# A change to a kernel

A Trainium2 kernel in Tile. Each change is traced through the code before it is run; then its result is given, and at the end why.

## The inputs

From the reference program:

~~~python
D_MODEL = 1024
BATCH = 1
SEQ = 1024
DEPTH = 2
N_MIXERS = 2
N_DIFF = (DEPTH + 1) // 2
N_GLA = DEPTH // 2
DIFF_HEADS = 8
DIFF_HEAD_DIM = 64
DIFF_V_DIM = 2 * DIFF_HEAD_DIM
DIFF_WIDTH = DIFF_HEADS * 2 * DIFF_HEAD_DIM
ROPE_THETA = 10000.0
Q_BLOCK = 128
LAMBDA_INIT_STD = 0.1
GLA_HEADS = 4
GLA_KEY_DIM = D_MODEL // 2
GLA_VAL_DIM = D_MODEL
GLA_DK = GLA_KEY_DIM // GLA_HEADS
GLA_DV = GLA_VAL_DIM // GLA_HEADS
GLA_GATE_RANK = 16
GLA_GATE_TEMP = 16.0
GLA_CHUNK = 64
D_FF = 2816
CONV_WIDTH = 3
NORM_EPS = 1e-6
kernel_name = 'hybrid_diffattn_gla_convffn'
_drawn_inputs = setup_inputs
def setup_inputs(seed: int = 0) -> dict:
    key = jax.random.key(seed)
    ks = jax.random.split(key, 20)
    f32 = jnp.float32
    def w(k, shape, fan_in):
        return jax.random.normal(k, shape, f32) * (fan_in ** -0.5)
    def gain(k, shape):
        return 1.0 + 0.01 * jax.random.normal(k, shape, f32)
    return {
        'x': jax.random.normal(ks[0], (BATCH, SEQ, D_MODEL), f32),
        'norm_mix': gain(ks[1], (DEPTH, D_MODEL)),
        'norm_ffn': gain(ks[2], (DEPTH, D_MODEL)),
        'norm_final': gain(ks[3], (D_MODEL,)),
        'diff_w_qkv': w(ks[4], (N_DIFF, D_MODEL, 3 * DIFF_WIDTH), D_MODEL),
        'diff_w_o': w(ks[5], (N_DIFF, DIFF_WIDTH, D_MODEL), DIFF_WIDTH),
        'diff_lambda': LAMBDA_INIT_STD * jax.random.normal(ks[6], (N_DIFF, 4, DIFF_HEAD_DIM), f32),
        'diff_subln': gain(ks[7], (N_DIFF, DIFF_V_DIM)),
        'gla_w_in': w(ks[8], (N_GLA, D_MODEL, 2 * GLA_KEY_DIM + 2 * GLA_VAL_DIM), D_MODEL),
        'gla_w_a1': w(ks[9], (N_GLA, D_MODEL, GLA_GATE_RANK), D_MODEL),
        'gla_w_a2': w(ks[10], (N_GLA, GLA_GATE_RANK, GLA_KEY_DIM), GLA_GATE_RANK),
        'gla_b_a': 0.1 * jax.random.normal(ks[11], (N_GLA, GLA_KEY_DIM), f32),
        'gla_norm': gain(ks[12], (N_GLA, GLA_DV)),
        'gla_w_o': w(ks[13], (N_GLA, GLA_VAL_DIM, D_MODEL), GLA_VAL_DIM),
        'ffn_w_up': w(ks[14], (DEPTH, D_MODEL, 2 * D_FF), D_MODEL),
        'ffn_conv_w': w(ks[15], (DEPTH, CONV_WIDTH, 2 * D_FF), CONV_WIDTH),
        'ffn_conv_b': 0.01 * jax.random.normal(ks[16], (DEPTH, 2 * D_FF), f32),
        'ffn_w_down': w(ks[17], (DEPTH, D_FF, D_MODEL), D_FF),
    }
def setup_inputs(seed=0):
    import zlib
    import numpy as np
    out = dict(_drawn_inputs(seed))
    spreads = {}
    factors = {'norm_mix': 3.114,
     'norm_ffn': 5.679,
     'norm_final': 35.906,
     'diff_subln': 5.497,
     'gla_norm': 64.0,
     'ffn_conv_b': 5.743,
     'gla_b_a': 2.875}
    for name, (base, spread) in spreads.items():
        noise = np.random.default_rng([zlib.crc32(name.encode()), seed]).standard_normal(out[name].shape)
        drawn = base * np.exp(spread * noise) if base else spread * noise
        out[name] = __import__('jax').numpy.asarray(drawn.astype(out[name].dtype))
    for name, factor in factors.items():
        out[name] = (out[name] * factor).astype(out[name].dtype)
    return out
~~~

## The kernel

This version passes the check below.

~~~python
import math
from contextlib import ExitStack
import numpy as np
import concourse.bass as bass
import concourse.tile as tile
from concourse import mybir
from concourse._compat import with_exitstack
F32 = mybir.dt.float32
F32R = mybir.dt.float32r
I32 = mybir.dt.int32
AF = mybir.ActivationFunctionType
ALU = mybir.AluOpType
PSUM = bass.MemoryType.PSUM
DRAM = bass.MemoryType.DRAM
P = 128
D = 1024
T = 1024
NT = T // P
KT = D // P
EPS = 1e-6
HEADS = 8
ROPE_THETA = 10000.0
LAMBDA_INIT = 0.8 - 0.6 * math.exp(-0.3 * 0)
NEG = -1.0e30
GH = 4
DK = 128
DV = 256
CH = 128
NCH = T // CH
LEVELS = (64, 32, 16, 8, 4, 2, 1)
FF = 2816
NF = FF // P
GROUP = 2
LAST = 4
UNITS = (1, 1, 1, 0, 1, 1, 1, 1)
@with_exitstack
def trunk(ctx, tc, x, norm_mix, norm_ffn, norm_final, wqk, wv, w_o, lam_in, subln,
          gqk, gv, gr, ga1, ga2, gba, gnorm, g_o, wup, conv, wdn,
          cos_t, sin_t, causal, lvl_mask, ident_in, out):
    nc = tc.nc
    const = ctx.enter_context(tc.tile_pool(name="const", bufs=1))
    wpool = ctx.enter_context(tc.tile_pool(name="wpool", bufs=2))
    small = ctx.enter_context(tc.tile_pool(name="small", bufs=4))
    slots = ctx.enter_context(tc.tile_pool(name="slots", bufs=1))
    psb = ctx.enter_context(tc.tile_pool(name="psb", bufs=2, space=PSUM))
    psm = ctx.enter_context(tc.tile_pool(name="psm", bufs=3, space=PSUM))
    dram = ctx.enter_context(tc.tile_pool(name="dram", bufs=1, space=DRAM))
    ident = const.tile([P, P], F32, name="ident")
    nc.sync.dma_start(ident, ident_in)
    ones_f = const.tile([P, P], F32, name="ones_f")
    nc.vector.memset(ones_f, 1.0)
    ones = const.tile([P, P], F32R, name="ones")
    nc.vector.tensor_copy(ones, ones_f)
    mhalf = const.tile([P, 1], F32, name="mhalf")
    nc.vector.memset(mhalf, -0.5)
    XH = const.tile([P, NT, KT, P], F32R, name="XH")
    XL = const.tile([P, NT, KT, P], F32R, name="XL")
    o_scr = dram.tile([2 * HEADS, P, T], F32, name="o_scr")
    h_scr = dram.tile([NT, P, D], F32, name="h_scr")
    def f32(ap):
        return ap.bitcast(F32)
    def slot(i, name, dt=F32, shape=None):
        return slots.tile(shape or [P, 1024], dt, name=name, tag=f"s{i}")
    class Ring:
        def __init__(self, ids, dt=F32):
            self.ids, self.n, self.dt = ids, 0, dt
        def __call__(self, name, shape=None, dt=None):
            i = self.ids[self.n % len(self.ids)]
            self.n += 1
            return slot(i, name, dt or self.dt, shape)
    def mm_ps(name):
        return psm.tile([P, 512], F32, name=name, tag="mm")
    def big_ps(name):
        return psb.tile([P, 1024], F32, name=name, tag="big")
    last_load = []
    def staged(src):
        st = wpool.tile([P, 1024], F32, name="st", tag="st", bufs=3)
        last_load.append(nc.sync.dma_start(st, src))
        return st
    def load_w(src, eng_lo=None):
        st = staged(src)
        hi, lo = (wpool.tile([P, 1024], F32R, name="w" + z, tag="w" + z, bufs=2) for z in "hl")
        nc.scalar.copy(hi, st)
        (eng_lo or nc.gpsimd).tensor_tensor(lo, st, f32(hi), op=ALU.subtract)
        return hi, lo
    def load_split(src, ih, il, name, eng_lo=None):
        st = staged(src)
        h, lo = slot(ih, name + "h", F32R), slot(il, name + "l", F32R)
        nc.scalar.copy(h, st)
        (eng_lo or nc.gpsimd).tensor_tensor(lo, st, f32(h), op=ALU.subtract)
        return h, lo
    def mm3(ps, ah, al, bh, bl, first, last):
        nc.tensor.matmul(ps, lhsT=ah, rhs=bh, start=first, stop=False)
        nc.tensor.matmul(ps, lhsT=ah, rhs=bl, start=False, stop=False)
        nc.tensor.matmul(ps, lhsT=al, rhs=bh, start=False, stop=last)
    def project_T(ps, w, hf):
        wh, wl = (z.rearrange("p (k c) -> p k c", k=KT) for z in w)
        pv = ps.rearrange("p (a b) -> p a b", a=4)
        tt = slice(4 * hf, 4 * hf + 4)
        for k in range(KT):
            mm3(pv, wh[:, k, :], wl[:, k, :], XH[:, tt, k, :], XL[:, tt, k, :],
                k == 0, k == KT - 1)
    def project_tok(ps, w2, t):
        for k in range(KT):
            wh, wl = (z.rearrange("p (k c) -> p k c", k=4) for z in w2[k // 4])
            mm3(ps, XH[:, t, k, :], XL[:, t, k, :], wh[:, k % 4, :], wl[:, k % 4, :],
                k == 0, k == KT - 1)
    def half(hf):
        return slice(512 * hf, 512 * hf + 512)
    def load_gain(src):
        return staged(src.broadcast_to([P, D]))
    def norm_scale(src, hn, gain, eng=None):
        ss = small.tile([P, 1], F32, name="ss")
        nc.scalar.activation(hn, src, AF.Square, accum_out=ss)
        ms = small.tile([P, 1], F32, name="ms")
        nc.vector.tensor_scalar(ms, ss, 1.0 / D, EPS, op0=ALU.mult, op1=ALU.add)
        rs = small.tile([P, 1], F32, name="rs")
        nc.gpsimd.tensor_tensor(rs, ms, mhalf, op=ALU.pow)
        (eng or nc.vector).scalar_tensor_tensor(hn, src, rs, gain, op0=ALU.mult, op1=ALU.mult)
        return hn
    def norm_to_X(hn, t):
        for g in range(2):
            pt = mm_ps("pt")
            for j in range(4):
                k = 4 * g + j
                nc.tensor.transpose(pt[:, j * P:(j + 1) * P], hn[:, k * P:(k + 1) * P], ident)
            pv = pt.rearrange("p (a b) -> p a b", a=4)
            dst = (slice(None), t, slice(4 * g, 4 * g + 4), slice(None))
            nc.scalar.copy(XH[dst], pv)
            nc.vector.tensor_tensor(XL[dst], pv, f32(XH[dst]), op=ALU.subtract)
    waiting = []
    def flush():
        while waiting:
            norm_to_X(*waiting.pop(0))
    def split_rows(src, i):
        hl = slot(i, "hl", F32R, [P, 2, 512])
        nc.vector.tensor_copy(hl[:, 0, :], src)
        nc.vector.tensor_tensor(hl[:, 1, :], src, f32(hl[:, 0, :]), op=ALU.subtract)
        return hl
    def rstd_rows(hl, y, tmp, n):
        ss = mm_ps("ssp")
        nc.tensor.matmul(ss, lhsT=ones, rhs=hl[:, 0, :], start=True, stop=False)
        nc.tensor.matmul(ss, lhsT=ones, rhs=hl[:, 1, :], start=False, stop=True)
        nc.vector.tensor_scalar(tmp, ss, 1.0 / n, EPS, op0=ALU.mult, op1=ALU.add)
        nc.scalar.activation(y, tmp, AF.Ln)
        nc.scalar.activation(y, y, AF.Exp, scale=-0.5)
        nc.vector.scalar_tensor_tensor(tmp, tmp, -0.5, y, op0=ALU.mult, op1=ALU.mult)
        nc.vector.tensor_tensor(tmp, tmp, y, op=ALU.mult)
        nc.vector.scalar_tensor_tensor(y, tmp, 1.5, y, op0=ALU.add, op1=ALU.mult)
    def accumulate_tile(res, t, pairs, res_src=None):
        old = res[t]
        if old is None:
            old = staged(res_src(t))
            res[t] = slot(t, f"res{t}")
        for dh in range(2):
            ps = mm_ps("pacc")
            for n, ((gh, gl), (wh, wl)) in enumerate(pairs):
                tok = slice(t * P, (t + 1) * P)
                mm3(ps, gh[:, tok], gl[:, tok], wh[:, half(dh)], wl[:, half(dh)],
                    n == 0, n == len(pairs) - 1)
            nc.vector.tensor_tensor(res[t][:, half(dh)], ps, old[:, half(dh)], op=ALU.add)
    HN = ([15, 22], [15, 16])
    G_SLOTS = ({0: (8, 9), 1: (10, 12), 2: (22, 25), 3: (11, 24), 4: (8, 9), 5: (10, 12), 6: (13, 26), 7: (20, 21)},
               {0: (8, 9), 1: (26, 10), 2: (18, 19), 3: (20, 21), 4: (8, 9), 5: (26, 10), 6: (24, 25), 7: (22, 23)})
    W_SLOTS = ({2: (14, 15), 3: (16, 17), 4: (18, 19), 5: (23, 14)},
               {2: (14, 15), 3: (16, 17), 4: (11, 12), 5: (13, 14)})
    class OutProjection:
        def __init__(self, layer, w_out, base, res_src):
            self.hn, self.slots, self.w_slots = Ring(HN[layer]), G_SLOTS[layer], W_SLOTS[layer]
            self.w_out, self.base, self.res_src = w_out, base, res_src
            self.res, self.g, self.pairs = [None] * NT, {}, {}
        def put(self, k, cols, y):
            if k not in self.g:
                ih, il = self.slots[k]
                self.g[k] = slot(ih, "gh", F32R), slot(il, "gl", F32R)
            gh, gl = self.g[k]
            nc.scalar.copy(gh[:, cols], y)
            nc.vector.tensor_tensor(gl[:, cols], y, f32(gh[:, cols]), op=ALU.subtract)
        def prepare(self, ks):
            for k in ks:
                g = self.g.get(k) or load_split(o_scr[self.base + k], *self.slots[k], "g", nc.vector)
                w = load_split(self.w_out[k], *self.w_slots[k], "w", nc.vector if k % 2 else None) if k in self.w_slots else load_w(self.w_out[k])
                self.pairs[k] = g, w
        def first_units(self):
            def begin():
                with tc.issue_after(last_load[-1].ins):
                    for t in range(NT if self.base == 0 else 6):
                        self.res[t] = slot(t, f"res{t}")
                        nc.sync.dma_start(self.res[t], self.res_src(t))
                self.prepare((0, 1))
            return ([begin]
                    + [lambda t=t: accumulate_tile(self.res, t, [self.pairs[0], self.pairs[1]], self.res_src)
                       for t in range(NT)])
        def rest(self, gain_src):
            self.prepare((2, 3))
            for t in range(NT):
                accumulate_tile(self.res, t, [self.pairs[2], self.pairs[3]])
            self.prepare((4, 6, 7, 5))
            gain = load_gain(gain_src)
            for t in range(NT):
                accumulate_tile(self.res, t, [self.pairs[k] for k in (4, 6, 7, 5)])
                flush()
                waiting.append((norm_scale(self.res[t], self.hn("hn"), gain), t))
    def ffn(layer, res, gain_src, after):
        cv = const.tile([P, 2 * NF, 4], F32, name="cv", tag="cv")
        nc.sync.dma_start(cv, conv[layer])
        u_ring = Ring(([25, 11, 24], [18, 19, 20])[layer])
        rest = [i for i in range(8, 27) if i not in u_ring.ids]
        gh_ring, gl_ring, wd_ring = Ring(rest[:4], F32R), Ring(rest[4:8], F32R), Ring(rest[8:])
        def up_tile(f, u):
            w = load_w(wup[layer, f])
            ps = big_ps("ps_u")
            for hf in range(2):
                project_T(ps[:, half(hf)], w, hf)
                flush()
            nc.scalar.activation(u, ps, AF.Identity, bias=cv[:, f, 3:4], scale=cv[:, f, 2:3])
            nc.vector.scalar_tensor_tensor(u[:, 1:], ps[:, :T - 1], cv[:, f, 1:2], u[:, 1:],
                                           op0=ALU.mult, op1=ALU.add)
            nc.vector.scalar_tensor_tensor(u[:, 2:], ps[:, :T - 2], cv[:, f, 0:1], u[:, 2:],
                                           op0=ALU.mult, op1=ALU.add)
        def gated(f):
            a, b = u_ring("a"), u_ring("b")
            up_tile(f, a)
            up_tile(NF + f, b)
            nc.scalar.activation(a, a, AF.Silu)
            nc.vector.tensor_tensor(a, a, b, op=ALU.mult)
            gh, gl = gh_ring("gh"), gl_ring("gl")
            nc.scalar.copy(gh, a)
            nc.gpsimd.tensor_tensor(gl, a, f32(gh), op=ALU.subtract)
            w = load_split(wdn[layer, f], *(wd_ring.ids[(wd_ring.n + i) % 8] for i in range(2)), "wd")
            wd_ring.n += 2
            return (gh, gl), w
        ready, left = [], NF
        for f in range(NF):
            ready.append(gated(f))
            if len(ready) == GROUP + 1 and left > LAST:
                for t in range(NT):
                    accumulate_tile(res, t, ready[:GROUP])
                ready = ready[GROUP:]
                left -= GROUP
        gain = load_gain(gain_src)
        for t in range(NT):
            accumulate_tile(res, t, ready)
            flush()
            after(t, norm_scale(res[t], u_ring("hn"), gain))
    temps = Ring([8, 10])
    def rope_stack_units(h, st):
        roped, vt = [temps("qr"), temps("kr")], temps("vt")
        sh = slot(12, "sh")
        QL = slot(9 + 2 * (h % 2), "ql", F32R)
        QH = [slot(4 * (h % 2) + m, f"qh{m}", F32R) for m in range(2)]
        KS = [slot(4 * (h % 2) + 2 + m, f"ks{m}", F32R) for m in range(2)]
        vh, vl = (slot(18 + i, "v" + "hl"[i], F32R) for i in range(2))
        st[h] = QH, QL, KS, vh, vl
        W = {}
        lo, up = slice(0, 64), slice(64, 128)
        def rope(s, hf):
            ps = mm_ps("psq")
            project_T(ps, W[s], hf)
            cols = half(hf)
            nc.vector.stream_shuffle(sh[:, cols], ps, [(i + 16) % 32 for i in range(32)])
            r = roped[s][:, cols]
            nc.vector.tensor_tensor(r, ps, st["cos"][:, cols], op=ALU.mult)
            nc.gpsimd.tensor_tensor(sh[:, cols], sh[:, cols], st["sin"][:, cols], op=ALU.mult)
            nc.gpsimd.tensor_tensor(r, r, sh[:, cols], op=ALU.add)
        def dma(dst, src):
            nc.sync.dma_start(f32(dst), f32(src))
        def stack_q():
            nc.scalar.copy(QH[0], roped[0])
            nc.gpsimd.tensor_tensor(QL, roped[0], f32(QH[0]), op=ALU.subtract)
            dma(QH[1][up], QH[0][up])
            dma(QH[1][lo], QH[0][up])
            dma(QH[0][up], QH[0][lo])
        def stack_k():
            kl = slot(12, "kl", F32R)
            nc.scalar.copy(KS[0], roped[1])
            nc.gpsimd.tensor_tensor(kl, roped[1], f32(KS[0]), op=ALU.subtract)
            dma(KS[1][up], KS[0][up])
            dma(KS[1][lo], kl[up])
            dma(KS[0][up], kl[lo])
        def value(hf):
            ps = mm_ps("psv")
            project_T(ps, W[2], hf)
            nc.scalar.copy(vt[:, half(hf)], ps)
        def value_T():
            for g in range(2):
                ps = mm_ps("psw")
                for j in range(4):
                    nc.tensor.transpose(ps[:, j * P:(j + 1) * P], vt[:, (4 * g + j) * P:(4 * g + j + 1) * P], ident)
                nc.scalar.copy(vh[:, half(g)], ps)
                nc.vector.tensor_tensor(vl[:, half(g)], ps, f32(vh[:, half(g)]), op=ALU.subtract)
        def load(s):
            W[s] = load_w((wqk[2 * h], wqk[2 * h + 1], wv[h])[s], nc.vector if h == 0 else None)
        return [lambda: (load(0), rope(0, 0)), lambda: rope(0, 1),
                lambda: (load(1), rope(1, 0), stack_q()), lambda: rope(1, 1),
                lambda: (load(2), value(0), stack_k()), lambda: value(1), value_T]
    def attention_consts(st):
        nc.scalar.preload_act_table_set("natural_log_exp_and_others")
        for name, i, src in (("cos", 20, cos_t), ("sin", 21, sin_t), ("mask", 22, causal)):
            st[name] = slot(i, name)
            nc.sync.dma_start(st[name], src)
        sub = const.tile([P, 1], F32, name="sub")
        nc.sync.dma_start(sub, subln)
        nc.vector.tensor_scalar(sub, sub, 1.0 - LAMBDA_INIT, None, op0=ALU.mult)
        lv = slot(23, "lv")[:, :256].rearrange("p (a b) -> p a b", a=4)
        nc.sync.dma_start(lv, lam_in.broadcast_to([P, 256]).rearrange("p (a b) -> p a b", a=4))
        lp = slot(24, "lp")[:, :64]
        ls = const.tile([P, 2], F32, name="ls")
        lam = const.tile([P, 1], F32, name="lam")
        for i in range(2):
            nc.vector.tensor_tensor(lp, lv[:, 2 * i, :], lv[:, 2 * i + 1, :], op=ALU.mult)
            nc.vector.tensor_reduce(ls[:, i:i + 1], lp, axis=mybir.AxisListType.X, op=ALU.add)
        nc.scalar.activation(ls, ls, AF.Exp)
        nc.vector.tensor_tensor(lam, ls[:, 0:1], ls[:, 1:2], op=ALU.subtract)
        nc.vector.tensor_scalar(lam, lam, LAMBDA_INIT, None, op0=ALU.add)
        st["sub"], st["lam"] = sub, lam
    def attention(st, proj, value_T):
        p1_ring, p2_ring = Ring([23, 24]), Ring([25])
        a_ring = Ring([14, 15, 16, 17], F32R)
        def scores(h, i):
            w = (i + 1) * P
            QH, QL, KS, _, _ = st[h]
            qt = slice(i * P, (i + 1) * P)
            rc = small.tile([P, 2], F32, name="rc")
            sums = small.tile([P, 2], F32, name="sums")
            p = []
            for m in range(2):
                rows = slice(64 * m, 64 * m + 64)
                s_ps = big_ps("s_ps")
                for c in range(0, w, 512):
                    n = min(512, w - c)
                    nc.tensor.matmul(s_ps[:, c:c + n], lhsT=QH[m][:, qt], rhs=KS[m][:, c:c + n],
                                     start=True, stop=False)
                    nc.tensor.matmul(s_ps[:, c:c + n], lhsT=QL[rows, qt], rhs=KS[m][rows, c:c + n],
                                     start=False, stop=True)
                pm = (p1_ring, p2_ring)[m](f"p{m}")
                nmax = small.tile([P, 1], F32, name="nmax")
                nc.vector.tensor_tensor_reduce(
                    out=pm[:, :w], in0=s_ps[:, :w], in1=st["mask"][:, T - w:], scale=-0.125,
                    scalar=3.0e38, op0=ALU.add, op1=ALU.min, accum_out=nmax)
                nc.scalar.activation(pm[:, :w], pm[:, :w], AF.Exp, bias=nmax, scale=-1.0,
                                     accum_out=sums[:, m:m + 1])
                p.append(pm)
            nc.vector.reciprocal(rc, sums)
            p1, p2 = p
            nc.vector.tensor_scalar(p2[:, :w], p2[:, :w], rc[:, 1:2], st["lam"], op0=ALU.mult, op1=ALU.mult)
            nc.vector.scalar_tensor_tensor(p1[:, :w], p1[:, :w], rc[:, 0:1], p2[:, :w],
                                           op0=ALU.mult, op1=ALU.subtract)
            return p1
        aT = {}
        def transposes(h, i, a):
            g, b = divmod(i, 2)
            if b == 0:
                aT[h, g] = [[a_ring("a" + z, [P, 4, 256]) for z in "hl"] for _ in range(g // 2 + 1)]
            for j0 in range(0, i + 1, 4):
                n = min(4, i + 1 - j0)
                pt = mm_ps("pta")
                for j in range(j0, j0 + n):
                    nc.tensor.transpose(pt[:, (j - j0) * P:(j - j0 + 1) * P], a[:, j * P:(j + 1) * P], ident)
                pv = pt.rearrange("p (a b) -> p a b", a=4)[:, :n, :]
                ah, al = (z[:, :n, b * P:(b + 1) * P] for z in aT[h, g][j0 // 4])
                nc.scalar.copy(ah, pv)
                nc.vector.tensor_tensor(al, pv, f32(ah), op=ALU.subtract)
        oT = {}
        def values(h, g):
            if g % 2 == 0:
                oT[h] = psm.tile([P, 512], F32, name="oT", tag="acc", bufs=1)
            o = oT[h][:, (g % 2) * 256:(g % 2) * 256 + 256]
            vh, vl = st[h][3:]
            nj = 2 * g + 2
            for j in range(nj):
                ah, al = aT[h, g][j // 4]
                q0 = P if j == nj - 1 else 0
                js = slice(j * P, (j + 1) * P)
                mm3(o[:, q0:], vh[:, js], vl[:, js], ah[:, j % 4, q0:], al[:, j % 4, q0:],
                    j == 0, j == nj - 1)
            if g % 2 == 1:
                finish(h, g // 2)
        def finish(h, hf):
            o = oT[h]
            a = slot(13, "sq", F32, [P, 2, 512])
            nc.scalar.activation(a[:, 0, :], o, AF.Square)
            hl = split_rows(a[:, 0, :], 26)
            def rest():
                y = a[:, 1, :]
                rstd_rows(hl, y, a[:, 0, :], P)
                nc.vector.scalar_tensor_tensor(y, o, st["sub"], y, op0=ALU.mult, op1=ALU.mult)
                if h == HEADS - 1:
                    proj.put(h, half(hf), y)
                else:
                    nc.sync.dma_start(o_scr[h, :, half(hf)], y)
            later.append(rest)
        pend, later = [], []
        def drain():
            while pend:
                h, i, a = pend.pop(0)
                transposes(h, i, a)
                if i % 2 == 1:
                    values(h, i // 2)
        for h in range(HEADS):
            units = rope_stack_units(h + 1, st) if h + 1 < HEADS else proj.first_units()
            next_v = units.pop() if h + 1 < HEADS else None
            for i in range(NT):
                a = scores(h, i)
                for _ in range(UNITS[i] if h + 1 < HEADS else 1):
                    if units:
                        units.pop(0)()
                while later:
                    later.pop(0)()
                drain()
                if i == 0 and value_T is not None:
                    value_T()
                pend.append((h, i, a))
            if h + 1 == HEADS:
                drain()
            for u in units:
                u()
                while later:
                    later.pop(0)()
            value_T = next_v
    def gla(proj):
        masks = slot(23, "masks", I32, [P, len(LEVELS), P])
        st0 = wpool.tile([P, 1024], F32, name="st", tag="st", bufs=3).bitcast(I32)
        mv = st0[:, :len(LEVELS) * P].rearrange("p (a b) -> p a b", a=len(LEVELS))
        nc.sync.dma_start(mv, lvl_mask)
        nc.gpsimd.tensor_copy(masks, mv)
        gn = const.tile([P, 2], F32, name="gn")
        nc.sync.dma_start(gn, gnorm)
        ba = const.tile([P, GH], F32, name="ba")
        nc.sync.dma_start(ba, gba)
        a2s = wpool.tile([P, 1024], F32, name="st", tag="st", bufs=3)[0:32, :GH * DK]
        for i in range(2):
            nc.sync.dma_start(a2s[16 * i:16 * i + 16], ga2)
        a2 = slot(25, "a2")[0:32, :GH * DK]
        nc.vector.tensor_copy(a2, a2s)
        z1 = slot(22, "z1")
        q, k, b, vs, sr, fac = {}, {}, {}, {}, {}, {}
        d_ring = Ring([8, 9, 10, 11])
        def gates():
            st = wpool.tile([P, 1024], F32, name="st", tag="st", bufs=3)
            a1f = st[:, :KT * 16].rearrange("p (k c) -> p k c", k=KT)
            nc.sync.dma_start(a1f, ga1)
            a1 = wpool.tile([P, 1024], F32R, name="wh", tag="wh", bufs=2).rearrange("p (k c) -> p k c", k=KT)
            nc.vector.memset(f32(a1[:, :, 32:]), 0.0)
            nc.vector.tensor_copy(a1[:, :, 0:16], a1f)
            nc.vector.tensor_tensor(a1[:, :, 16:32], a1f, f32(a1[:, :, 0:16]), op=ALU.subtract)
            for hf in range(2):
                ps = mm_ps("psz")
                pv = ps.rearrange("p (a b) -> p a b", a=4)
                tt = slice(4 * hf, 4 * hf + 4)
                for kk in range(KT):
                    nc.tensor.matmul(pv, lhsT=a1[:, kk, :], rhs=XH[:, tt, kk, :], start=kk == 0, stop=False)
                    nc.tensor.matmul(pv, lhsT=a1[:, kk, :], rhs=XL[:, tt, kk, :], start=False, stop=kk == KT - 1)
                nc.scalar.copy(z1[0:32, half(hf)], ps[0:32])
        def qk_units(hd):
            q[hd], k[hd] = slot(2 * (hd % 2), "q"), slot(2 * (hd % 2) + 1, "k")
            W = {}
            def unit(s, hf):
                if hf == 0:
                    W[s] = load_w(gqk[2 * hd + s])
                ps = mm_ps("psq")
                project_T(ps, W[s], hf)
                if s == 0:
                    nc.scalar.mul(q[hd][:, half(hf)], ps, DK ** -0.5)
                else:
                    nc.scalar.copy(k[hd][:, half(hf)], ps)
                flush()
            return [lambda s=s, hf=hf: unit(s, hf) for s in range(2) for hf in range(2)]
        def r_units(hd):
            sr[hd] = [slot(6 + e, "r") for e in range(2)]
            W = {}
            def unit(e, hf):
                if hf == 0:
                    W[e] = load_w(gr[2 * hd + e])
                ps = mm_ps("psr")
                project_T(ps, W[e], hf)
                last = nc.scalar.activation(sr[hd][e][:, half(hf)], ps, AF.Silu)
                if e == 1 and hf == 1:
                    with tc.issue_after(getattr(last, "ins", last)):
                        nc.scalar.preload_act_table_set("natural_log_exp_and_others")
            return [lambda e=e, hf=hf: unit(e, hf) for e in range(2) for hf in range(2)]
        def v_units(hd):
            vs[hd] = [[slot(14 + 2 * i + hf, "v" + "hl"[i], F32R, [P, 4, DV]) for hf in range(2)] for i in range(2)]
            W = []
            def unit(t):
                if t == 0:
                    W.extend(load_w(gv[2 * hd + i]) for i in range(2))
                ps = mm_ps("psv")
                project_tok(ps[:, :DV], W, t)
                vh, vl = (z[t // 4][:, t % 4, :] for z in vs[hd])
                nc.scalar.copy(vh, ps[:, :DV])
                nc.vector.tensor_tensor(vl, ps[:, :DV], f32(vh), op=ALU.subtract)
            return [lambda t=t: unit(t) for t in range(NT)]
        def decay(hd):
            b[hd] = slot(4 + hd % 2, "b")
            bb, e = b[hd], slot(12, "e")
            for hf in range(2):
                ps = mm_ps("psg")
                nc.tensor.matmul(ps, lhsT=a2[:, hd * DK:(hd + 1) * DK], rhs=z1[0:32, half(hf)], start=True, stop=True)
                nc.scalar.activation(e[:, half(hf)], ps, AF.Abs, bias=ba[:, hd:hd + 1])
                nc.vector.tensor_scalar(bb[:, half(hf)], ps, ba[:, hd:hd + 1], 0.0, op0=ALU.add, op1=ALU.min)
            nc.scalar.activation(e, e, AF.Exp, scale=-1.0)
            nc.scalar.activation(e, e, AF.Ln, bias=1.0)
            nc.gpsimd.tensor_tensor(e, bb, e, op=ALU.subtract)
            for c in range(0, T, CH):
                nc.vector.tensor_tensor_scan(bb[:, c:c + CH], ones_f, e[:, c:c + CH], 0.0,
                                             op0=ALU.mult, op1=ALU.add)
        def chunk(z, c):
            return z[:, c * P:(c + 1) * P]
        def level_units(hd):
            acc = slot(24, "acc")
            av = acc.rearrange("p (c i) -> p c i", c=NCH)
            qq, kk, bb = q[hd], k[hd], b[hd]
            def diagonal():
                ps = big_ps("psl")
                for c in range(NCH):
                    nc.tensor.matmul(chunk(ps, c), lhsT=chunk(kk, c), rhs=chunk(qq, c), start=True, stop=True)
                nc.vector.tensor_tensor(av, ps.rearrange("p (c i) -> p c i", c=NCH),
                                        ident[:, None, :].broadcast_to([P, NCH, P]), op=ALU.mult)
            def prepare(m):
                d = d_ring("d")
                def blocks(z):
                    return z.rearrange("p (n w) -> p n w", w=2 * m)
                bv, dv = blocks(bb), blocks(d)
                mid = bv[:, :, m - 1:m].broadcast_to([P, T // (2 * m), m])
                nc.vector.tensor_tensor(dv[:, :, :m], mid, bv[:, :, :m], op=ALU.subtract)
                nc.vector.tensor_tensor(dv[:, :, m:], bv[:, :, m:], mid, op=ALU.subtract)
                nc.scalar.activation(d, d, AF.Exp, scale=1.0 / 16)
                nc.gpsimd.tensor_tensor(dv[:, :, :m], dv[:, :, :m], blocks(kk)[:, :, :m], op=ALU.mult)
                nc.gpsimd.tensor_tensor(dv[:, :, m:], dv[:, :, m:], blocks(qq)[:, :, m:], op=ALU.mult)
                return d
            def put(n, d):
                ps = big_ps("psl")
                for c in range(NCH):
                    nc.tensor.matmul(chunk(ps, c), lhsT=chunk(d, c), rhs=chunk(d, c), start=True, stop=True)
                nc.vector.copy_predicated(av, masks[:, n:n + 1, :].broadcast_to([P, NCH, P]),
                                          ps.rearrange("p (c i) -> p c i", c=NCH))
            return av, diagonal, prepare, put
        def across(hd):
            bv = b[hd].rearrange("p (c w) -> p c w", c=NCH)
            tot = bv[:, :, CH - 1:CH]
            fac[hd] = small.tile([P, NCH, 1], F32, name="fac", tag="fac", bufs=2)
            nc.scalar.activation(fac[hd], tot, AF.Exp, scale=1.0 / 16)
            kd, qd = d_ring("kd"), d_ring("qd")
            kv = kd.rearrange("p (c w) -> p c w", c=NCH)
            nc.vector.tensor_tensor(kv, tot.broadcast_to([P, NCH, CH]), bv, op=ALU.subtract)
            nc.scalar.activation(kd, kd, AF.Exp, scale=1.0 / 16)
            nc.scalar.activation(qd, b[hd], AF.Exp, scale=1.0 / 16)
            nc.gpsimd.tensor_tensor(k[hd], kd, k[hd], op=ALU.mult)
            nc.vector.tensor_tensor(q[hd], qd, q[hd], op=ALU.mult)
        def inside(hd, av):
            EH, EL = (slot(18 + i, "e" + "hl"[i], F32R, [P, 4, 2, P]) for i in range(2))
            O = slot(20, "odd", F32R, [P, 2, 4, P])
            for src, hi, lo in ((av[:, 0::2, :], EH[:, :, 0, :], EL[:, :, 0, :]),
                                (av[:, 1::2, :], O[:, 0], O[:, 1])):
                nc.scalar.copy(hi, src)
                nc.gpsimd.tensor_tensor(lo, src, f32(hi), op=ALU.subtract)
            return EH, EL, O
        def cross(hd, A):
            EH, EL, _ = A
            ps = mm_ps("psx")
            for B in range(4):
                nc.tensor.matmul(ps[:, B * P:(B + 1) * P], lhsT=chunk(k[hd], 2 * B), rhs=chunk(q[hd], 2 * B + 1),
                                 start=True, stop=True)
            pv = ps.rearrange("p (c i) -> p c i", c=4)
            nc.scalar.copy(EH[:, :, 1, :], pv)
            nc.vector.tensor_tensor(EL[:, :, 1, :], pv, f32(EH[:, :, 1, :]), op=ALU.subtract)
            for z, own, other in ((k[hd], 0, 1), (q[hd], 1, 0)):
                zv = z.rearrange("p (n c w) -> p n c w", n=4, c=2)[:, :, own, :]
                f = fac[hd].rearrange("p (n c) w -> p n c w", c=2)[:, :, other, :]
                nc.vector.tensor_tensor(zv, zv, f.broadcast_to([P, 4, P]), op=ALU.mult)
        def key_T(hd):
            kT = [d_ring("kt", None, F32R) for _ in range(2)]
            for c0, n in ((0, 4), (4, 2)):
                ps = mm_ps("psk")
                for c in range(n):
                    nc.tensor.transpose(chunk(ps, c), chunk(k[hd], c0 + c), ident)
                cols = slice(c0 * P, (c0 + n) * P)
                nc.scalar.copy(kT[0][:, cols], ps[:, :n * P])
                nc.vector.tensor_tensor(kT[1][:, cols], ps[:, :n * P], f32(kT[0][:, cols]), op=ALU.subtract)
            return kT
        def state(hd, B, kT, S):
            ps = mm_ps("pss")
            vh, vl = vs[hd]
            for i in range(2):
                c = 2 * B + i
                mm3(ps[:, :DV], chunk(kT[0], c), chunk(kT[1], c), vh[c // 4][:, c % 4, :], vl[c // 4][:, c % 4, :],
                    i == 0, i == 1)
            if B == 0:
                nc.vector.tensor_copy(S[:, 0, :], ps[:, :DV])
            else:
                f = small.tile([P, 1], F32, name="f")
                nc.vector.tensor_tensor(f, fac[hd][:, 2 * B, :], fac[hd][:, 2 * B + 1, :], op=ALU.mult)
                nc.vector.scalar_tensor_tensor(S[:, B, :], S[:, B - 1, :], f, ps[:, :DV], op0=ALU.mult, op1=ALU.add)
        def outputs(hd, hf, A, S):
            EH, EL, O = A
            vh, vl = vs[hd]
            o = big_ps("og")
            for e in range(2):
                es = slice(e * P, (e + 1) * P)
                for B in (2 * hf, 2 * hf + 1):
                    c = 512 * e + (B % 2) * 256
                    ov = o[:, c:c + 256]
                    v = [(z[B // 2][:, (2 * B) % 4, es], z[B // 2][:, (2 * B) % 4 + 1, es]) for z in (vh, vl)]
                    mm3(ov.rearrange("p (c i) -> p c i", c=2), v[0][0], v[1][0], EH[:, B], EL[:, B], True, False)
                    mm3(ov[:, P:], v[0][1], v[1][1], O[:, 0, B, :], O[:, 1, B, :], False, B == 0)
                    if B:
                        nc.tensor.matmul(ov, lhsT=S[:, B - 1, es], rhs=q[hd][:, B * 256:B * 256 + 256],
                                         start=False, stop=True)
            return o
        def finish(hd, hf, o):
            a = slot(12, "sq", F32, [P, 2, 512])
            nc.scalar.activation(a, o.rearrange("p (e i) -> p e i", e=2), AF.Square)
            nc.gpsimd.tensor_tensor(a[:, 0, :], a[:, 0, :], a[:, 1, :], op=ALU.add)
            hl = split_rows(a[:, 0, :], 13)
            return lambda: normed(hd, hf, o, a, hl)
        def normed(hd, hf, o, a, hl):
            y = a[:, 1, :]
            rstd_rows(hl, y, a[:, 0, :], DV)
            for e in range(2):
                r = sr[hd][e][:, half(hf)]
                nc.gpsimd.tensor_tensor(r, r, y, op=ALU.mult)
                nc.vector.scalar_tensor_tensor(r, o[:, half(e)], gn[:, e:e + 1], r, op0=ALU.mult, op1=ALU.mult)
                if hd == GH - 1:
                    proj.put(2 * hd + e, half(hf), r)
                else:
                    nc.sync.dma_start(o_scr[HEADS + 2 * hd + e, :, half(hf)], r)
        def run(units, n=1):
            for _ in range(n):
                if units:
                    units.pop(0)()
        for u in qk_units(0):
            u()
        nc.scalar.preload_act_table_set("natural_log_exp_and_others")
        gates()
        decay(0)
        for hd in range(GH):
            vu = v_units(hd)
            run(vu, 2)
            av, diagonal, prepare, put = level_units(hd)
            diagonal()
            ds = []
            for n, m in enumerate(LEVELS):
                ds.append(prepare(m))
                if n >= 1:
                    put(n - 1, ds[n - 1])
                run(vu)
            put(len(LEVELS) - 1, ds[-1])
            run(vu, NT)
            last = hd == GH - 1
            nxt = r_units(hd) + (proj.first_units() if last else qk_units(hd + 1))
            if not last:
                nxt = nxt[4:] + nxt[:4]
            across(hd)
            A = inside(hd, av)
            run(nxt)
            cross(hd, A)
            run(nxt)
            kT = key_T(hd)
            S = slot(21, "S", F32, [P, 3, DV])
            for B in range(3):
                if B < 2:
                    run(nxt)
                state(hd, B, kT, S)
            if not last:
                decay(hd + 1)
            run(nxt, 2)
            rest = finish(hd, 0, outputs(hd, 0, A, S))
            run(nxt, 2)
            rest()
            rest = finish(hd, 1, outputs(hd, 1, A, S))
            run(nxt, 1)
            rest()
            run(nxt, NT)
    st = {}
    gain = load_gain(norm_mix[0:1, :])
    x_ring, h_ring = Ring([14, 15, 16, 17]), Ring([4, 5, 6, 7])
    hns = []
    for t in range(NT):
        xt = x_ring("xt")
        nc.sync.dma_start(xt, x[t * P:(t + 1) * P, :])
        hns.append(norm_scale(xt, h_ring("hn0"), gain))
        if t == 0:
            attention_consts(st)
            units = rope_stack_units(0, st)
        norm_to_X(hns[t], t)
        if t == 5:
            units[0]()
    for u in units[1:-1]:
        u()
    proj = OutProjection(0, w_o, 0, lambda t: x[t * P:(t + 1) * P, :])
    attention(st, proj, units[-1])
    proj.rest(norm_ffn[0:1, :])
    def keep(t, hn):
        nc.sync.dma_start(h_scr[t], proj.res[t])
        waiting.append((hn, t))
    ffn(0, proj.res, norm_mix[1:2, :], keep)
    proj2 = OutProjection(1, g_o, HEADS, lambda t: h_scr[t])
    gla(proj2)
    proj2.rest(norm_ffn[1:2, :])
    ffn(1, proj2.res, norm_final, lambda t, hn: nc.sync.dma_start(out[t * P:(t + 1) * P, :], hn))
def _constants():
    f4 = np.float32
    pos = np.arange(64)
    quad, r = pos // 32, pos % 32
    freq = 16 * quad + r % 16
    inv = (1.0 / (ROPE_THETA ** (np.arange(0, 64, 2, dtype=np.float64) / 64))).astype(f4)
    ang = (np.arange(T, dtype=f4)[None, :] * inv[freq][:, None]).astype(np.float64)
    sign = np.where(r < 16, -1.0, 1.0)[:, None]
    cos = np.tile(np.cos(ang), (2, 1)).astype(f4)
    sin = np.tile(np.sin(ang) * sign, (2, 1)).astype(f4)
    causal = np.zeros((P, T), f4)
    causal[:, T - P:] = np.where(np.arange(P)[None, :] <= np.arange(P)[:, None], 0.0, NEG)
    j, i = np.arange(P)[:, None], np.arange(P)[None, :]
    masks = np.zeros((P, len(LEVELS), P), np.int32)
    for n, m in enumerate(LEVELS):
        masks[:, n, :] = (j // (2 * m) == i // (2 * m)) & (j % (2 * m) < m) & (i % (2 * m) >= m)
    return cos, sin, causal, masks, np.eye(P, dtype=f4)
def _stationary(w):
    n = w.shape[1] // P
    return np.ascontiguousarray(w.reshape(KT, P, n, P).transpose(2, 1, 0, 3)).reshape(n, P, KT * P)
def _moving(w):
    n = w.shape[1] // 256
    return np.ascontiguousarray(w.reshape(2, 4, P, n, 256).transpose(3, 0, 2, 1, 4)).reshape(2 * n, P, 1024)
def _rope_order():
    pos = np.arange(64)
    quad, r = pos // 32, pos % 32
    one = np.where(r < 16, 16 * quad + r, 32 + 16 * quad + r - 16)
    return np.concatenate([one, 64 + one])
def _layout(a):
    order = _rope_order()
    wq = a["diff_w_qkv"][0]
    qk = _stationary(wq[:, :2048]).reshape(2, HEADS, P, KT, P)[..., order]
    qk = np.ascontiguousarray(qk.transpose(1, 0, 2, 3, 4)).reshape(2 * HEADS, P, 1024)
    wi = a["gla_w_in"][0]
    gqk = _stationary(wi[:, :1024]).reshape(2, GH, P, 1024)
    gqk = np.ascontiguousarray(gqk.transpose(1, 0, 2, 3)).reshape(2 * GH, P, 1024)
    cw = np.concatenate([a["ffn_conv_w"], a["ffn_conv_b"][:, None, :]], axis=1)
    cw = cw.reshape(2, 4, 2 * NF, P).transpose(0, 3, 2, 1)
    cos, sin, causal, masks, eye = _constants()
    return {
        "x": a["x"][0], "norm_mix": a["norm_mix"], "norm_ffn": a["norm_ffn"],
        "norm_final": a["norm_final"][None, :],
        "wqk": qk, "wv": _stationary(wq[:, 2048:]),
        "w_o": a["diff_w_o"][0].reshape(HEADS, P, D),
        "lam": a["diff_lambda"].reshape(1, 256),
        "subln": a["diff_subln"].reshape(P, 1),
        "gqk": gqk, "gv": _moving(wi[:, 1024:2048]), "gr": _stationary(wi[:, 2048:]),
        "ga1": a["gla_w_a1"][0].reshape(KT, P, 16).transpose(1, 0, 2),
        "ga2": a["gla_w_a2"][0], "gba": a["gla_b_a"].reshape(GH, DK).T,
        "gnorm": a["gla_norm"].reshape(2, P).T,
        "g_o": a["gla_w_o"][0].reshape(HEADS, P, D),
        "wup": np.stack([_stationary(w) for w in a["ffn_w_up"]]),
        "conv": cw, "wdn": a["ffn_w_down"].reshape(2, NF, P, D),
        "cos": cos, "sin": sin, "causal": causal, "masks": masks, "eye": eye,
    }
def kernel(**inputs):
    import concourse.bacc as _bacc
    from concourse.bass_utils import run_bass_kernel_spmd as _run
    nc = _bacc.Bacc("TRN2", target_bir_lowering=False, num_devices=1)
    arrays, args = {}, []
    for name, a in _layout({k: np.asarray(v) for k, v in inputs.items()}).items():
        a = np.ascontiguousarray(a)
        arrays[f"in_{name}_dram"] = a
        args.append(nc.dram_tensor(f"in_{name}_dram", a.shape, mybir.dt.from_np(a.dtype), kind="ExternalInput").ap())
    args.append(nc.dram_tensor("out_0_dram", (T, D), F32, kind="ExternalOutput").ap())
    with tile.TileContext(nc, schedule_with_timeline_sim=True) as tc:
        trunk(tc, *args)
    r = _run(nc, [arrays], core_ids=[0])
    return r.results[0]["out_0_dram"].reshape(1, T, D)
~~~

## The check

Each version is built for the chip and then run in the instruction-level simulator with its race detector on. The run must end, and the outputs must be finite and agree with the reference within bounds. A version can fail by a data race, a semaphore race, a deadlock, NaN or inf, wrong values, a read of memory that it has not written, or a refusal by the build. The simulator fills memory that was never written with NaN and refuses most reads of bytes that still belong to an earlier tile. Tile gives a tile its slot at its first write; tiles of one tag take their slots in the order in which the code first writes them, while other ready work may be reordered; a deadlock over slots is found when the kernel is built.

## Change 1, to the kernel above

~~~diff
--- before.py
+++ after.py
@@ -77,7 +77,15 @@
         st = wpool.tile([P, 1024], F32, name="st", tag="st", bufs=3)
         last_load.append(nc.sync.dma_start(st, src))
         return st
+    order, loaded = [], []
     def load_w(src, eng_lo=None):
+        while len(loaded) < 2 and order:
+            s = order.pop(0)
+            loaded.append((s, split_w(s, eng_lo)))
+        s, w = loaded.pop(0)
+        assert str(s) == str(src), (s, src)
+        return w
+    def split_w(src, eng_lo=None):
         st = staged(src)
         hi, lo = (wpool.tile([P, 1024], F32R, name="w" + z, tag="w" + z, bufs=2) for z in "hl")
         nc.scalar.copy(hi, st)
@@ -380,11 +388,13 @@
             o = oT[h]
             a = slot(13, "sq", F32, [P, 2, 512])
             nc.scalar.activation(a[:, 0, :], o, AF.Square)
+            on = slot(27, "on", F32, [P, 512])
+            nc.scalar.mul(on, o, st["sub"])
             hl = split_rows(a[:, 0, :], 26)
             def rest():
                 y = a[:, 1, :]
                 rstd_rows(hl, y, a[:, 0, :], P)
-                nc.vector.scalar_tensor_tensor(y, o, st["sub"], y, op0=ALU.mult, op1=ALU.mult)
+                nc.vector.tensor_tensor(y, on, y, op=ALU.mult)
                 if h == HEADS - 1:
                     proj.put(h, half(hf), y)
                 else:
@@ -527,7 +537,7 @@
                 nc.vector.tensor_tensor(dv[:, :, m:], bv[:, :, m:], mid, op=ALU.subtract)
                 nc.scalar.activation(d, d, AF.Exp, scale=1.0 / 16)
                 nc.gpsimd.tensor_tensor(dv[:, :, :m], dv[:, :, :m], blocks(kk)[:, :, :m], op=ALU.mult)
-                nc.gpsimd.tensor_tensor(dv[:, :, m:], dv[:, :, m:], blocks(qq)[:, :, m:], op=ALU.mult)
+                nc.vector.tensor_tensor(dv[:, :, m:], dv[:, :, m:], blocks(qq)[:, :, m:], op=ALU.mult)
                 return d
             def put(n, d):
                 ps = big_ps("psl")
@@ -611,16 +621,18 @@
         def finish(hd, hf, o):
             a = slot(12, "sq", F32, [P, 2, 512])
             nc.scalar.activation(a, o.rearrange("p (e i) -> p e i", e=2), AF.Square)
+            for e in range(2):
+                r = sr[hd][e][:, half(hf)]
+                nc.vector.scalar_tensor_tensor(r, o[:, half(e)], gn[:, e:e + 1], r, op0=ALU.mult, op1=ALU.mult)
             nc.gpsimd.tensor_tensor(a[:, 0, :], a[:, 0, :], a[:, 1, :], op=ALU.add)
             hl = split_rows(a[:, 0, :], 13)
-            return lambda: normed(hd, hf, o, a, hl)
-        def normed(hd, hf, o, a, hl):
+            return lambda: normed(hd, hf, a, hl)
+        def normed(hd, hf, a, hl):
             y = a[:, 1, :]
             rstd_rows(hl, y, a[:, 0, :], DV)
             for e in range(2):
                 r = sr[hd][e][:, half(hf)]
                 nc.gpsimd.tensor_tensor(r, r, y, op=ALU.mult)
-                nc.vector.scalar_tensor_tensor(r, o[:, half(e)], gn[:, e:e + 1], r, op0=ALU.mult, op1=ALU.mult)
                 if hd == GH - 1:
                     proj.put(2 * hd + e, half(hf), r)
                 else:
@@ -672,6 +684,16 @@
             run(nxt, 1)
             rest()
             run(nxt, NT)
+    for h in range(HEADS):
+        order += [wqk[2 * h], wqk[2 * h + 1], wv[h]]
+    for layer, w_out in enumerate((w_o, g_o)):
+        order += [w_out[k] for k in (0, 1, 6, 7)] + [wup[layer, f + n] for f in range(NF) for n in (0, NF)]
+        if layer == 0:
+            order += [gqk[0], gqk[1]]
+            for hd in range(GH):
+                order += [gv[2 * hd], gv[2 * hd + 1]]
+                order += [gqk[2 * hd + 2], gqk[2 * hd + 3]] if hd + 1 < GH else []
+                order += [gr[2 * hd], gr[2 * hd + 1]]
     st = {}
     gain = load_gain(norm_mix[0:1, :])
     x_ring, h_ring = Ring([14, 15, 16, 17]), Ring([4, 5, 6, 7])
~~~

### Trace

1. The hunks, in order.
   - `load_w` becomes a queue: `order` lists sources, `loaded` holds up to two split weights, and `split_w` is the old body. It touches tags `st` (3 bufs) and `wh`/`wl` (2 bufs each).
   - Attention `finish`: new tile `on` [P,512] F32, tag `s27`, written by ScalarE from PSUM `oT`. The last product reads `on` instead of `o`.
   - GLA `prepare`: the `m:` half product moves from GpSimd to VectorE.
   - GLA `finish`/`normed`: the product `r = o * gn * r` moves out of the returned lambda, ahead of the rms factor. It touches slots 6 and 7 (`sr`) and PSUM `og`.
   - The `order` list is built before the first `load_gain`.

2. Does the order of `order` agree with the calls? Attention asks `wqk[2h]`, `wqk[2h+1]`, `wv[h]` through `load(0..2)`. Then `begin` asks w_out 0 and 1, and `prepare((4, 6, 7, 5))` uses `load_w` only for 6 and 7, since W_SLOTS holds 2 to 5. The FFN asks f, NF+f. GLA asks gqk 0, 1, then per head gv pair, next gqk pair (because of `nxt[4:] + nxt[:4]`), gr pair. For head 3 it asks gv, gr. All agree, so the assert holds as long as equal slices print alike, which the code gives no reason to doubt.

3. Could prefetching deadlock on two buffers? A first trip: `load_w(wqk[0])` splits wqk[0] and wqk[1]. The next call splits wv[0], which needs the slot of wqk[0], whose readers `rope(0,0)` and `rope(0,1)` are earlier in code. The tight case is a pair: `load_w(w_out[1])` also splits w_out[6] while 0 and 1 stay live for eight `accumulate_tile` calls. Copy of w6 waits, holding one `st` buffer. The accumulates need at most the two `st` tiles of `res_src` for t=6, 7 in layer 1, and two buffers remain. The accumulates are not behind w6 in any tag, so they can run, free w0, and let w6 in.

4. The same question for gv: `load_w(gv[1])` splits gqk[2] with gv[0], gv[1] live to `unit(7)`. The v units write tag `mm` and slots 14 to 17 and need no `st` tile. After `load_w(w_out[7])`, wup[0] holds one `st`, g5 and w5 pass through the others, and `gain` takes one. No cycle appears. The `a1` tile in `gates` takes a `wh` buffer after gv[0], in the place of gqk[1], whose readers came before. That closes too.

5. Space for `s27`, in bytes per partition: slots 27×4096 = 110592; XH and XL 65536; wpool (3+2+2)×4096 = 28672; ident, ones_f, ones 1536; cv 704; six small const tiles at 32 each 192; small 7×4×32 + 64 = 960. The sum is 208192 (204800+1536+704+192+960). Adding 2048 gives 210240, below the limit of about 208 KiB.

6. `nc.scalar.mul(on, o, st["sub"])`: ScalarE reads PSUM and takes a [128,1] operand as scale, as the Trainium skill's ScalarE page on activation LUTs allows. `sub` is written in `attention_consts`. `on` is read in `rest`, and the `later` list is emptied before the following `finish`, so one buffer suffices. The product y·(o·sub) is the old value up to rounding.

7. The `prepare` move: `dv[:, :, m:]` and `qq` are both SBUF, float32, on all partitions, and VectorE may read both. The earlier Exp on `d` is a tracked dependency. Nothing arises.

8. The moved product in GLA `finish`: who writes `sr[hd][e][:, half(hf)]` before it? Only the Silu in `r_units`, whose list is e0h0, e0h1, e1h0, e1h1. For hd=0, `nxt` is four qk units followed by these four. The calls: `run(nxt)` after `inside` takes qk 1; `run(nxt)` after `cross` takes qk 2; the B loop for B=0, 1 takes qk 3 and 4. After `decay(hd + 1)`, `run(nxt, 2)` takes r e0h0 and e0h1.

9. Next comes `rest = finish(hd, 0, outputs(hd, 0, A, S))`. Its new loop for e=1 executes `nc.vector.scalar_tensor_tensor(r, o[:, half(e)], gn[:, e:e + 1], r, ...)` with r = `sr[0][1][:, 0:512]`. The units e1h0 and e1h1 run only in the following `run(nxt, 2)`. Formerly the first read of `sr` was in `rest()`, after that line. Now the read of slot 7's tile "r" precedes every write of it.

10. Does an earlier write close it? `sr[hd] = [slot(6 + e, "r") ...]` makes a fresh tile for each head. Slot 7 last held `res7` of the first projection, another tile. The product is the first instruction to touch the new tile, as input and output at once, so it reads bytes that were never written under this tile. Tile orders accesses by code order, so the Silu follows as a later write and cannot supply this read. If the read were permitted, the Silu would afterwards overwrite the product and lose `o * gn`, giving wrong values.

11. For hd=3, `nxt` starts with the r units, so all four have run by the B loop and that head is sound. Heads 0, 1 and 2 all carry the fault; hf=1 is sound there, since e1h1 has run.

12. Weighing: the prefetch queue, the space and the new operands close. The read of `sr[0][1]` before its Silu is certain on every schedule and is met first at head 0. The wrong values it would cause come after it. The forecast is a read of memory not yet written under that tile.

Verdict before the run: it reads memory that it has not written, or goes out of bounds (chance of passing: 3 in 100).

### Result

The version read memory that it had not written, or went out of bounds.

~~~text
RuntimeError: Attempt to read data for sbuf tensor r_10629 (id: 1206) accessed memory that's potentially conflicting with
  - res7_4498 (line 63, id: 704)
~~~

## Trying a fix

Steps 9 and 10 found this: r_10629 (id 1206) is a GLA "r" tile, read in slot 7 before its Silu; the bytes still belong to res7_4498 (line 63, id 704). The e=1 units must precede `finish(hd, 0, ...)` in heads 0 to 2.

~~~diff
--- before.py
+++ after.py
@@ -677,5 +677,5 @@
             if not last:
                 decay(hd + 1)
-            run(nxt, 2)
+            run(nxt, 2 if last else 4)
             rest = finish(hd, 0, outputs(hd, 0, A, S))
             run(nxt, 2)
~~~

Heads 0 to 2 run four qk units, then all four r units, before `finish` first reads `sr`; the following `run` calls meet an empty list. Head 3 keeps its order, so its accumulates and res slots see no new wait. The moved units take one "mm" tile each and the same weight order, with no extra space. A fault in the prefetch queue or attention, hidden until now, remains the main risk. Chance of passing: 86 in 100.

The patched version passed the check.

The run confirms that all four Silu units now come before the moved product in heads 0 to 2; the patched version was not run on a chip. The patch cures the fault and keeps the change whole. It gives up the two e=1 units as work between `finish(hd, 0, ...)` and `rest()`. Moving the product back into `normed` would also do. No hunk was tested alone.

## Why change 1 failed

The deciding rule is that, for most reads, the bytes of a tile may not be read before they are written under that tile. The simulator enforces it, and the message shows it at work. Before the change the product stood in `normed`, which `rest()` called only after a second `run(nxt, 2)` had written both e=1 halves.

A chip would be harmed too, though this was not run. By the code the product uses stale data and the later Silu overwrites it, so the e=1 tile loses `o * gn` in its first 512 columns, in heads 0, 1 and 2.

The trace in hindsight. The forecast was right. Steps 8 to 10 decided it and hold, with `res7` named in advance as the old holder of slot 7. Step 11 holds as well: head 3 has its r units first, and the patch leaves its order alone. The space total of step 5 recounts to 210240 bytes, below about 208 KiB. Steps 3 and 4 argued the absence of a slot cycle from the printed tags, not from a full schedule. The pass of the patched version settles that the space suffices, and that the assert and the buffer counts hold with the prefetch order of change 1 as written.

To carry over. When a product that reads a tile is moved earlier in code whose writers are units popped from a list, count the pops up to the new place for each head and each half, including any rotation of the list.
